# A change to a kernel

A Trainium2 kernel in raw Bass for eight cores. Each change is traced through the code before it is run; then its result is given, and at the end why.

## The inputs

From the reference program:

~~~python
D_MODEL = 1024
BATCH = 8
SEQ = 4096
DEPTH = 1
CHUNK = 64
D_MIX = D_MODEL
EPS = 1e-6
NEG_INF = -1e30
ATTN_WIDTH = D_MIX // 2
ATTN_HEAD_DIM = 64
ATTN_Q_HEADS = ATTN_WIDTH // ATTN_HEAD_DIM
ATTN_KV_HEADS = 2
ATTN_GROUP = ATTN_Q_HEADS // ATTN_KV_HEADS
WINDOW = 128
WINDOW_CHUNKS = WINDOW // CHUNK
ROPE_THETA = 10000.0
HGRN_WIDTH = D_MIX - ATTN_WIDTH
HGRN_EXPAND = 128
HGRN_HEADS = HGRN_WIDTH // HGRN_EXPAND
HGRN_KEY_DIM = HGRN_EXPAND
HGRN_VAL_DIM = HGRN_WIDTH // HGRN_HEADS
D_FF = 2816
FFN_RES_WEIGHT = 0.5
N_SUBLAYERS = 3
N_MOD = 3 * N_SUBLAYERS
PROJ_WIDTHS = (ATTN_WIDTH, ATTN_KV_HEADS * ATTN_HEAD_DIM, ATTN_KV_HEADS * ATTN_HEAD_DIM,
               HGRN_WIDTH, HGRN_WIDTH, HGRN_WIDTH, HGRN_WIDTH)
PROJ_OFFSETS = tuple(int(o) for o in np.cumsum(PROJ_WIDTHS)[:-1])
D_PROJ = int(sum(PROJ_WIDTHS))
kernel_name = "hybrid_swa_sink_hgrn2_macaron_block"
def setup_inputs(seed: int = 0) -> dict:
    key = jax.random.key(seed)
    ks = jax.random.split(key, 16)
    f32 = jnp.float32
    x = jax.random.normal(ks[0], (BATCH, SEQ, D_MODEL), f32)
    c = jax.random.normal(ks[1], (BATCH, D_MODEL), f32)
    offset = jax.random.randint(ks[2], (BATCH, 1), 0, 64, dtype=jnp.int32) * CHUNK
    positions = (offset + jnp.arange(SEQ, dtype=jnp.int32)[None, :]).astype(jnp.int32)
    w_cond = jax.random.normal(ks[3], (DEPTH, D_MODEL, N_MOD * D_MODEL), f32) * (0.5 * D_MODEL ** -0.5)
    b_cond = jax.random.normal(ks[4], (DEPTH, N_MOD * D_MODEL), f32) * 0.01
    norm_pre = 1.0 + 0.02 * jax.random.normal(ks[5], (DEPTH, N_SUBLAYERS, D_MODEL), f32)
    norm_post = 1.0 + 0.02 * jax.random.normal(ks[6], (DEPTH, N_SUBLAYERS, D_MODEL), f32)
    ffn_w_in = jax.random.normal(ks[7], (DEPTH, 2, D_MODEL, 2 * D_FF), f32) * (D_MODEL ** -0.5)
    ffn_w_out = jax.random.normal(ks[8], (DEPTH, 2, D_FF, D_MODEL), f32) * (D_FF ** -0.5)
    w_mix_in = jax.random.normal(ks[9], (DEPTH, D_MODEL, D_PROJ), f32) * (D_MODEL ** -0.5)
    w_mix_out = jax.random.normal(ks[10], (DEPTH, D_MIX, D_MODEL), f32) * (D_MIX ** -0.5)
    attn_sinks = jax.random.normal(ks[11], (DEPTH, ATTN_Q_HEADS), f32)
    hgrn_lb_logits = 1.0 + 0.1 * jax.random.normal(ks[12], (DEPTH + 1, HGRN_WIDTH), f32)
    hgrn_gnorm = 1.0 + 0.02 * jax.random.normal(ks[13], (DEPTH, HGRN_VAL_DIM), f32)
    return {"x": x, "c": c, "positions": positions, "w_cond": w_cond, "b_cond": b_cond,
            "norm_pre": norm_pre, "norm_post": norm_post, "ffn_w_in": ffn_w_in,
            "ffn_w_out": ffn_w_out, "w_mix_in": w_mix_in, "w_mix_out": w_mix_out,
            "attn_sinks": attn_sinks, "hgrn_lb_logits": hgrn_lb_logits, "hgrn_gnorm": hgrn_gnorm}
~~~

## The kernel

This version passes the check below. Parts that the changes do not touch are left out, as marked.

~~~python
import numpy as np
from contextlib import ExitStack
import ml_dtypes
import concourse.bass as bass
import concourse.mybir as mybir
from concourse.bass_utils import run_bass_kernel_spmd
F32 = mybir.dt.float32
BF16 = mybir.dt.bfloat16
I32 = mybir.dt.int32
AF = mybir.ActivationFunctionType
ALU = mybir.AluOpType
AX = mybir.AxisListType
S = 4096
D = 1024
DFF = 2816
NF = DFF // 128
TB = 512
# ... lines 18 to 23 left out
NCHUNK = 34
OUT_SPLIT = ((0, 2), (2, 6), (6, 10), (10, 14), (14, 18), (18, 22))
MG = dict(F=0, V=1, G=2, Y=3, Q=4, K=5, O0=6, O1=7)
MGW = dict(F=512, V=512, G=512, Y=512, Q=512, K=256, O0=512, O1=512)
# ... lines 28 to 30 left out
LAST = NJ - 1
# ... lines 32 to 40 left out
for _j in range(NJ):
    if NBK[_j] == 1:
        SEQ.append([(f, 0) for f in range(NF)])
    else:
        SEQ.append([(f, i) for i in range(2) for f in range(3)] + [(f, i) for f in range(3, NF) for i in range(2)])
# ... lines 46 to 49 left out
RI = {}
# ... lines 51 to 54 left out
        for _i in range(NBK[_j]):
            for _t in range(4):
                OI[_j, _n, _i, _t] = len(OI) + 1
    for _i in range(NBK[_j]):
        for _t in range(4):
            RI[_j, _i, _t] = len(RI) + 1
CI = {}
for _j in range(NJ):
    for _n, _i, _c in STEPS[_j]:
        if _i == NBK[_j] - 1 and _c < 5 and not (_j == LAST and _n == 1):
            CI[_j, _n, _c] = len(CI) + 1
NORMS = [("F", 0, 0), ("F", 0, 1), ("F", 1, 0), ("F", 1, 1), ("F", 2, 0)]
for _j in range(2, LAST):
    if next_mixer(_j) is not None:
        NORMS.append(("M", next_mixer(_j)))
    NORMS.append(("F", _j + 1, 0))
NQ = {key: q for q, key in enumerate(NORMS)}
MODS = [1, 0, 2, 4, 3, 5, 7, 6, 8]
MI = {v: i for i, v in enumerate(MODS)}
MOD_SUM = {}
MOD_PE = {}
MOD_FIN = {}
for _v, _sums, _pe, _fin in (
# ... lines 78 to 87 stand in the diff
    MOD_FIN[_fin] = _v
PE_AT = dict(qk=(0, 11), qkT=(3, 11), sc=(4, 11), pv=(6, 11), feat=(6, 11), k2T=(7, 11), st=(8, 11), rs=(9, 11), ro=(12, 11),
             cat=(48, 2), mo=(49, 2), F=(50, 2))
# ... lines 91 to 111 stand in the diff
    return 2 * tile + kb
class Land:
    def __init__(self, h):
        self.h = h
        self.n = 0
    def next(self):
        self.n += 1
        return self.h, 16 * self.n
def build():
    nc = bass.Bass("TRN2", target_bir_lowering=False)
    def din(name, shape, dt=F32):
        return nc.dram_tensor(name, shape, dt, kind="ExternalInput").ap()
    x_d = din("x", [S, D])
    ccol_d = din("ccol", [128, 8])
    pos_d = din("pos", [128, NT], I32)
    wcond_d = din("w_cond", [9, 128, 8, D])
    bcol_d = din("b_col", [128, 9, 8])
    brow_d = din("b_row", [128, 3, D])
    npre_d = din("npre", [128, 3, 8])
    npost_d = din("npost", [128, 3, D])
    wf_d = din("w_ffn", [2, NCHUNK, 128, 2048])
    wm_d = din("w_mix", [8, 128, 4096])
    sinks_d = din("sinks", [128, 8])
# ... lines 135 to 140 left out
    out_d = nc.dram_tensor("out", [S, D], F32, kind="ExternalOutput").ap()
    x1_d = nc.dram_tensor("x1s", [S, D], F32).ap()
    x2_d = nc.dram_tensor("x2s", [S, D], F32).ap()
    rope_d = nc.dram_tensor("rope_s", [128, 2, NT * 32], F32).ap()
    wf_s = nc.dram_tensor("wf_s", [2, NCHUNK, 128, 2048], BF16).ap()
    wm_s = nc.dram_tensor("wm_s", [8, 128, 4096], BF16).ap()
    with ExitStack() as es:
        V, A, G_, P, SP = nc.vector, nc.scalar, nc.gpsimd, nc.tensor, nc.sync
# ... lines 149 to 155 left out
        s_cT, s_yo = sem("cat_transposed"), sem("mix_out")
# ... lines 157 to 159 left out
        s_yt, s_ee, s_xx, s_k2, s_sb = sem("y_tanh"), sem("exp_b"), sem("exp_minus_b"), sem("k2_moved"), sem("state_moved")
# ... lines 161 to 163 left out
        s_ff, s_gu, s_gs, s_scan = sem("forget"), sem("g_silu"), sem("g_scaled"), sem("log_cumsum")
        s_rope, s_den, s_cat = sem("rope"), sem("attn_den"), sem("attn_cat")
        s_q1, s_qt, s_dec, s_kt, s_x2, s_k2t = sem("q_silu"), sem("q_tilde"), sem("decay"), sem("k_tilde"), sem("x_decay"), sem("k2")
        s_st, s_scm, s_red, s_reps, s_cat2 = sem("state"), sem("scores_masked"), sem("rec_sumsq"), sem("rec_eps"), sem("rec_cat")
        s_ym, s_yeps, s_yres = sem("mix_scaled"), sem("mix_eps"), sem("mix_res")
# ... lines 169 to 172 left out
        d_wm, d_wf1 = sem("cast_wm"), sem("cast_wf1")
# ... lines 174 to 180 left out
        d_om = [Land(sem("om%d" % i)) for i in range(4)]
# ... lines 182 to 193 left out
        def at(name, shape, dt, off):
            n = 1
            for x in shape[1:]:
                n *= x
            n *= 2 if dt is BF16 else 4
            assert base + off + n <= limit, (name, base + off + n, limit)
            return nc.alloc_sbuf_tensor_at(name, shape, dt, offset=base + off)
        def take(name, shape, dt):
# ... lines 202 to 205 left out
            t = at(name, shape, dt, pos[0])
# ... lines 207 to 223 left out
        Gt = take("G", [128, 3, D], BF16)
        fw = [take("fw%d" % i, [128, 2048], BF16) for i in range(5)]
        act0 = take("act", [128, NF, TB], BF16)
        hF = take("hF", [128, 8, TB], BF16)
        xin = [take("xin%d" % i, [128, D], F32) for i in range(2)]
        xn = [take("xn%d" % i, [128, D], BF16) for i in range(4)]
        ob = [take("ob%d" % i, [128, D], F32) for i in range(4)]
        xre = [take("xre%d" % i, [128, D], F32) for i in range(2)]
# ... lines 232 to 234 left out
        R = pos[0]
# ... lines 236 to 240 left out
        lb = take("lnf", [128, 4, TB], F32)
        gs = take("gs", [128, 4, 512], BF16)
        gu = take("gu", [128, 512], F32)
        ta = take("ta", [128, TB], F32)
        ee = take("ee", [128, TB], F32)
        xx = take("xx", [128, TB], F32)
        qt = take("qt", [128, 2, TB], BF16)
        kt = take("kt", [128, TB], BF16)
        k2T = take("k2T", [128, TB], BF16)
        dec = take("dec", [128, 4, 8], F32)
        qkT = [take("qkT%d" % i, [128, 640], BF16) for i in range(3)]
        qkr = take("qkr", [128, 640], BF16)
        vbe = [take("vbe%d" % i, [128, 2, 65], BF16) for i in range(3)]
        PTs = take("PTs", [128, 2, 2, 512], BF16)
        cat_off = pos[0]
        cat = take("cat", [128, 4, D], BF16)
        catT = take("catT", [128, 8, 128], BF16)
        Sf = take("Sf", [128, 7, 128], F32)
        Sb = take("Sb", [128, 8, 128], BF16)
        carry = take("carry", [128, 4, 128], F32)
        k2 = take("k2c", [128, 4, 128], BF16)
        scm = [take("scm%d" % i, [128, 4, 128], BF16) for i in range(2)]
        cs = take("cs", [128, 2, 128], F32)
        dn = [take("dn%d" % i, [128, 2, 8], F32) for i in range(2)]
        ost = [take("ost%d" % i, [128, 8], F32) for i in range(2)]
# ... lines 266 to 273 stand in the diff
        fw.append(at("fw5", [128, 2048], BF16, R + 45056))
        acc = at("acc", [128, D], F32, R + 49152)
        brow = at("brow", [128, D], F32, R + 53248)
        npo = at("npo", [128, D], F32, R + 57344)
        rc = at("rc", [128, NT, 32], F32, R + 61440)
        act1 = at("act2", [128, NF, TB], BF16, R + 65536)
        ob2_off = R + 88064
        for i in range(4):
            ob.append(at("obb%d" % i, [128, D], F32, ob2_off + 4096 * i))
        ang, rr, kf, mk_ = (at(nm, [128, NT, 32], F32, ob2_off + 4096 * i) for i, nm in enumerate(("ang", "rr", "kf", "mk_")))
        tail = R + 104448
        posf = at("posf", [128, NT], F32, tail)
        posi = at("posi", [128, NT], I32, tail + 128)
        invf = at("invf", [128, 32], F32, tail + 256)
        ccol = at("ccol", [128, 8], F32, tail + 384)
        lbl = at("lbl", [128, 2, 4], F32, tail + 416)
        lbt = at("lbt", [128, 4], F32, tail + 448)
        fwe = [at("fwe%d" % i, [128, 2048], BF16, R + 4096 * i) for i in range(12)]
        hFs, acts = (hF, hF2), (act0, act1)
        MIX_END = MIX_LAG + NB
        FW = {}
        PREV = {}
        in_slot = {}
# ... lines 297 to 323 left out
        def released(j, c):
            if c < NF:
                return s_up, GI[j, c, NBK[j] - 1]
            n, ci = divmod(c - NF, 6)
            return (s_chunk, CI[j, n, ci]) if ci < 5 else (s_out, OI[j, n, NBK[j] - 1, 3])
        XIN = {}
# ... lines 330 to 335 left out
        XRE = {}
# ... lines 337 to 341 left out
        for n, key in enumerate(order):
# ... lines 343 to 346 left out
            if was is None:
                free = (s_xn, 8)
            elif was[0] == "O":
                free = (s_yres, was[1] * 4 + was[2] + 1)
            else:
                free = (s_ores, RI[was[1], was[2] // 4, was[2] % 4])
            XRE[key] = (xre[n % 2],) + d_xre[n % 2].next() + free
        OB = {}
        X1S = {}
        X2S = {}
# ... lines 357 to 367 left out
        for T in range(NT):
            X2S[T] = d_om[T % 4].next()
        MW = {}
# ... lines 371 to 378 left out
        def pe():
# ... lines 380 to 407 left out
            def gate(j, f, i, p):
                gi = GI[j, f, i]
                h = hFs[i]
                wt, land, value = FW[j, f]
                w3 = wt[:].rearrange("p (k c) -> p k c", c=256)
                P.wait_ge(land, value)
# ... lines 414 to 451 left out
            def out_chunk(j, n, i, ci, half):
                f0, f1 = OUT_SPLIT[ci]
                wt, land, value = FW[j, NF + n * 6 + ci]
                if half == 0:
                    P.wait_ge(land, value)
                    if n == 0:
                        P.wait_ge(s_act, GI[j, f1 - 1, i])
                for tt in (2 * half, 2 * half + 1):
                    if ci == 0:
                        out_free(j, n, i, tt)
                    for f in range(f0, f1):
                        mt = P.matmul(bank(tt), lhsT=acts[i][:, f, tt * 128:(tt + 1) * 128], rhs=wt[:, (f - f0) * 512:(f - f0 + 1) * 512],
                                      start=(f == 0), stop=(f == NF - 1))
# ... lines 465 to 468 left out
            def out_tile(j, tt):
                out_free(j, 1, 0, tt)
                for ci, (f0, f1) in enumerate(OUT_SPLIT):
                    wt, land, value = FW[j, NF + 6 + ci]
                    P.wait_ge(land, value)
                    for f in range(f0, f1):
                        mt = P.matmul(bank(tt), lhsT=acts[0][:, f, tt * 128:(tt + 1) * 128], rhs=wt[:, (f - f0) * 512:(f - f0 + 1) * 512],
                                      start=(f == 0), stop=(f == NF - 1))
                mt.then_inc(s_out, 1)
            def feat(b, m, name, c, done):
                wt, land, value = MW[m, name]
                P.wait_ge(land, value)
# ... lines 481 to 483 left out
            def tokn(b, m, name, tt, done):
                wt, land, value = MW[m, name]
                P.wait_ge(land, value)
# ... lines 487 to 489 left out
            def qk_proj(m, tt):
                wq, land, value = MW[m, "Q"]
                P.wait_ge(land, value)
                wk, land, value = MW[m, "K"]
                P.wait_ge(land, value)
# ... lines 495 to 499 left out
            def qk_T(T):
                P.wait_ge(s_rope, 6 * (T + 1))
# ... lines 502 to 533 left out
            def state_add(C):
# ... lines 535 to 538 left out
                for t in range(4):
                    for a in range(2):
                        mt = P.matmul(bank(X0 + a)[:, t * 128:(t + 1) * 128], lhsT=k2[a * 64:(a + 1) * 64, t, :],
# ... lines 542 to 563 left out
            def cat_T(T):
# ... lines 565 to 567 left out
                mt.then_inc(s_cT, 1)
            def mix_out(T):
                P.wait_ge(s_cc, T + 1)
                for n, name in enumerate(("O0", "O1")):
                    wt, land, value = MW[T // 4, name]
                    P.wait_ge(land, value)
# ... lines 574 to 721 left out
        def actp():
# ... lines 723 to 727 left out
            A.activation(out=ca[:], in_=ccol[:], func=AF.Tanh, scale=0.5).then_inc(s_misc_a, 1)
            def x_square(q, tt):
                t, land, value = XIN[q, tt]
                A.wait_ge(land, value)
# ... lines 732 to 734 left out
            def h_move(q, dcs, h, k):
                for dc in dcs:
# ... lines 737 to 739 left out
                    A.activation(out=h[:, dc, :], in_=bank16(b)[:, i * 512:(i + 1) * 512], func=AF.Identity,
                                 scale=a_col[:, k, dc:dc + 1], bias=sh_col[:, k, dc:dc + 1]).then_inc(s_hev, 1)
            def gate_tanh(j, f, i, p):
# ... lines 743 to 748 left out
                A.activation(out=tg[(gi - 1) % 2][:], in_=bank(2 * (p % 2)), func=AF.Tanh, scale=0.5).then_inc(s_tanh, 1)
            def out_square(j, n, i, tt):
                k = OI[j, n, i, tt]
                A.wait_ge(s_out, k)
                if k > 2:
                    A.wait_ge(s_osq, k - 2)
                A.activation(out=tg[k % 2][:], in_=bank(tt), func=AF.Square,
                             accum_out=est[(RI[j, i, tt] - 1) % 8][:, n:n + 1]).then_inc(s_osq, 1)
            def before(j, h):
                m, mn = mixer_of(j), next_mixer(j)
                if m is not None:
                    T0 = 4 * m
                    if h in (0, 2):
                        g_tanh(T0 + 2 + h // 2)
                    t = WHEN.get(("act", "sq", h))
                    if t is not None:
                        T = T0 + t
                        A.wait_ge(s_oo, T + 1)
                        A.wait_ge(s_gs, T0 + 4)
                        if T:
                            A.wait_ge(s_red, T)
                        A.activation(out=osq[:], in_=bank(Y1), func=AF.Square).then_inc(s_sq, 1)
                    t = WHEN.get(("act", "vb", h))
                    if t is not None:
                        T = T0 + t
# ... lines 774 to 790 stand in the diff
                        for kb in ((0, 1) if T else (1,)):
                            A.wait_ge(s_sc, exi(T, kb))
                            parts = ((0, 128, 0, 64), (64, 128, 64, 128)) if kb == 0 else ((0, 64, 0, 64), (0, 128, 64, 128))
                            b = X0 if kb == 0 else Y0
                            for p0, p1, q0, q1 in parts:
                                mt = A.activation(out=PTs[p0:p1, :, kb, :].rearrange("p g (j t) -> p g j t", t=128)[:, :, :, q0:q1],
                                                  in_=bank(b, 2)[p0:p1].rearrange("p (g j t) -> p g j t", g=2, t=128)[:, :, :, q0:q1],
                                                  func=AF.Exp, scale=0.125, bias=negc[p0:p1, 0:1])
                            mt.then_inc(s_ex, 1)
                    t = WHEN.get(("act", "yt", h))
                    if t is not None:
                        T = T0 + t
                        A.wait_ge(s_py, T + 1)
                        if T:
                            A.wait_ge(s_qt, T)
                        A.activation(out=ta[:], in_=bank(Y0), func=AF.Tanh, scale=0.5).then_inc(s_yt, 1)
                    t = WHEN.get(("act", "k2", h))
                    if t is not None:
                        A.wait_ge(s_kT, T0 + t + 1)
                        A.activation(out=k2[:], in_=bank16(Y1)[:, 0:512].rearrange("p (t d) -> p t d", d=128), func=AF.Copy).then_inc(s_k2, 1)
                    t = WHEN.get(("act", "sb0", h))
                    if t is not None:
                        T = T0 + t
# ... lines 814 to 818 left out
                    t = WHEN.get(("act", "sb", h))
# ... lines 820 to 823 left out
                    if t is not None:
                        A.wait_ge(s_cT, T0 + t + 1)
# ... lines 826 to 833 left out
                if mn is not None:
                    t = WHEN.get(("act", "ft", h))
                    if t is not None:
                        C = 4 * mn + t
                        A.wait_ge(s_pf, C + 1)
                        if t:
                            A.wait_ge(s_ff, C)
                        elif C:
                            A.wait_ge(s_qt, C)
                        A.activation(out=ta[:], in_=bank(Y0), func=AF.Tanh, scale=0.5).then_inc(s_ft, 1)
                    t = WHEN.get(("act", "xsq", h))
                    if t is not None:
                        x_square(NQ["M", mn], t)
                kind, d0, d1 = ACT_H.get(h, (None, 0, 0))
                if kind == "M" and mn is not None:
                    h_move(NQ["M", mn], range(d0, d1), hM, 1)
                elif kind == "F" and j < LAST:
                    h_move(NQ["F", j + 1, 0], range(d0, d1), hF, 0 if JOBS[j + 1][0] == 0 else 2)
                if h in FSQ and j < LAST:
                    x_square(NQ["F", j + 1, 0], FSQ[h])
                if j < LAST and NBK[j + 1] == 2 and h in (60, 62, 64, 66):
                    x_square(NQ["F", j + 1, 1], (h - 60) // 2)
                if mn is not None:
                    if h in ACT_V:
                        tt = ACT_V[h]
                        A.wait_ge(s_pv, 4 * mn + tt + 1)
                        A.activation(out=vt[:, tt, :], in_=bank((Y1, Y0, X0, X1)[tt]), func=AF.Copy).then_inc(s_vc, 1)
# ... lines 861 to 868 stand in the diff
                    if h in ACT_G:
                        g_tanh(4 * mn + ACT_G[h])
            def g_tanh(n):
                tt = n % 4
                A.wait_ge(s_pg, n + 1)
                if tt:
                    A.wait_ge(s_gs, n)
                elif n:
                    A.wait_ge(s_red, n)
                A.activation(out=gu[:], in_=bank((Y1, Y0)[tt % 2]), func=AF.Tanh, scale=0.5).then_inc(s_gt, 1)
            def setup(j, f):
                if j == 0 and f == 7:
                    A.wait_ge(s_mc, 2)
                    A.activation(out=lbt[:], in_=lbt[:], func=AF.Tanh, scale=0.5).then_inc(s_misc_a, 1)
                    A.wait_ge(s_mc, 3)
                    A.activation(out=esink[:], in_=esink[:], func=AF.Exp).then_inc(s_misc_a, 1)
                if j == 0 and f == 9:
                    A.wait_ge(s_rt, 18)
                    A.activation(out=kf[:], in_=rc[:], func=AF.Sin).then_inc(s_misc_a, 1)
                    A.activation(out=ang[:], in_=rr[:], func=AF.Sin).then_inc(s_misc_a, 1)
            for tt in range(4):
                x_square(0, tt)
            A.wait_ge(s_modc, 2)
# ... lines 892 to 915 left out
        def dve():
# ... lines 917 to 923 left out
            def x_eps(q, tt):
# ... lines 925 to 927 left out
                V.tensor_scalar(out=t[:, 1:2], in0=t[:, 0:1], scalar1=D * EPS, scalar2=None, op0=ALU.add).then_inc(s_xeps, 1)
# ... lines 929 to 983 left out
            def out_scale(j, n, i, tt):
# ... lines 985 to 990 left out
                if n == 1:
                    e = est[(RI[j, i, tt] - 1) % 8]
                    V.tensor_scalar(out=e[:, 2:3], in0=e[:, 0:1], scalar1=e[:, 1:2], scalar2=D * EPS, op0=ALU.add, op1=ALU.add).then_inc(s_oeps, 1)
            def out_res(j, i, tt):
                o = OB[j, i, tt][0]
                e = est[(RI[j, i, tt] - 1) % 8]
                x, land, value, _, _ = XRE["R", j, 4 * i + tt]
                V.wait_ge(s_opw, RI[j, i, tt])
                V.wait_ge(land, value)
# ... lines 1000 to 1005 left out
            def scan(C):
                c = C % 4
                V.wait_ge(s_ln, C // 4 + 1)
                V.tensor_tensor_scan(out=lb[:, c, :], data0=rmask[:], data1=lb[:, c, :], initial=0.0, op0=ALU.mult, op1=ALU.add).then_inc(s_scan, 1)
            def rope(T):
                m, tt = divmod(T, 4)
                V.wait_ge(CS[m][0], CS[m][1])
                V.wait_ge(s_vb, T + 1)
                if T:
                    V.wait_ge(s_qt, T)
                cb = cs[:, 0, tt * 32:(tt + 1) * 32].unsqueeze(1).broadcast_to([128, 10, 32])
                sb = cs[:, 1, tt * 32:(tt + 1) * 32].unsqueeze(1).broadcast_to([128, 10, 32])
                qk3 = bank(X0, 2)[:, 0:640].rearrange("p (h d) -> p h d", d=64)
                o3 = qkr[:].rearrange("p (h d) -> p h d", d=64)
                n = 6 * T
                V.tensor_tensor(out=ra, in0=qk3[:, :, 0:32], in1=cb, op=ALU.mult).then_inc(s_rope, 1)
                V.tensor_tensor(out=rb, in0=qk3[:, :, 32:64], in1=sb, op=ALU.mult).then_inc(s_rope, 1)
                V.wait_ge(s_rope, n + 2)
                V.tensor_tensor(out=o3[:, :, 0:32], in0=ra, in1=rb, op=ALU.subtract).then_inc(s_rope, 1)
                V.wait_ge(s_rope, n + 3)
                V.tensor_tensor(out=ra, in0=qk3[:, :, 32:64], in1=cb, op=ALU.mult).then_inc(s_rope, 1)
                V.tensor_tensor(out=rb, in0=qk3[:, :, 0:32], in1=sb, op=ALU.mult).then_inc(s_rope, 1)
                V.wait_ge(s_rope, n + 5)
                V.tensor_tensor(out=o3[:, :, 32:64], in0=ra, in1=rb, op=ALU.add).then_inc(s_rope, 1)
            def attn_norm(T):
# ... lines 1031 to 1038 stand in the diff
                                in1=esink[:].rearrange("p (b h) -> p b h", h=4), op=ALU.add).then_inc(s_den, 1)
                V.wait_ge(s_den, 2 * T + 1)
                V.reciprocal(out=d[:, 1, :], in_=d[:, 0, :]).then_inc(s_den, 1)
                V.wait_ge(s_den, 2 * T + 2)
                V.tensor_tensor(out=cat[:, tt, 0:512].rearrange("p (b h d) -> p b h d", h=4, d=64), in0=o4[:, :, :, 0:64],
                                in1=d[:, 1, :].rearrange("p (b h) -> p b h", h=4).unsqueeze(3).broadcast_to([128, 2, 4, 64]),
                                op=ALU.mult).then_inc(s_cat, 1)
            def q_tilde(C):
                V.wait_ge(s_yt, C + 1)
                V.scalar_tensor_tensor(out=ta[:], in0=ta[:], scalar=1.0, in1=bank(Y0), op0=ALU.add, op1=ALU.mult).then_inc(s_q1, 1)
                V.wait_ge(s_ee, C + 1)
                V.wait_ge(s_q1, C + 1)
                V.scalar_tensor_tensor(out=qt[:, C % 2, :], in0=ta[:], scalar=-QSC, in1=ee[:], op0=ALU.mult, op1=ALU.mult).then_inc(s_qt, 1)
            def decay(C):
                c = C % 4
                V.wait_ge(s_ee, C + 1)
                V.tensor_copy(out=dec[:, c, :], in_=ee[:].rearrange("p (n t) -> p n t", t=64)[:, :, 63]).then_inc(s_dec, 1)
                V.wait_ge(s_xx, C + 1)
                V.scalar_tensor_tensor(out=kt[:], in0=ff[:, c, :], scalar=1.0, in1=xx[:], op0=ALU.subtract, op1=ALU.mult).then_inc(s_kt, 1)
            def k2_make(C):
                c = C % 4
                V.wait_ge(s_kt, C + 1)
                V.tensor_tensor(out=xx[:].rearrange("p (n t) -> p n t", t=64), in0=xx[:].rearrange("p (n t) -> p n t", t=64),
                                in1=dec[:, c, :].unsqueeze(2).broadcast_to([128, 8, 64]), op=ALU.mult).then_inc(s_x2, 1)
                V.wait_ge(s_x2, C + 1)
                V.scalar_tensor_tensor(out=k2T[:], in0=ff[:, c, :], scalar=1.0, in1=xx[:], op0=ALU.subtract, op1=ALU.mult).then_inc(s_k2t, 1)
            def state(C):
# ... lines 1066 to 1068 left out
                    V.wait_ge(s_sb, 2 * C)
                else:
                    V.wait_ge(s_zero, 1)
                for n in range(8):
                    src = carry[:, c, :] if n == 0 else Sf[:, n - 1, :]
                    dst = carry[:, c, :] if n == 7 else Sf[:, n, :]
                    if n:
                        V.wait_ge(s_st, 8 * C + n)
                    if n == 7:
                        V.wait_ge(s_sb, 2 * C + 1)
                    V.scalar_tensor_tensor(out=dst, in0=src, scalar=dec[:, c, n:n + 1],
                                           in1=bank(X0 + n % 2)[:, (n // 2) * 128:(n // 2 + 1) * 128],
                                           op0=ALU.mult, op1=ALU.add).then_inc(s_st, 1)
            def mask(C):
                V.wait_ge(s_rs, C + 1)
                V.tensor_tensor(out=scm[C % 2][:], in0=bank(Y0).rearrange("p (t q) -> p t q", q=128),
                                in1=hmask[:].unsqueeze(1).broadcast_to([128, 4, 128]), op=ALU.mult).then_inc(s_scm, 1)
            def rec_sum(C):
                o = ost[C % 2]
                V.wait_ge(s_sq, C + 1)
                V.tensor_reduce(out=o[:, 0:4], in_=osq[:].rearrange("p (t e) -> p t e", e=128), axis=AX.X, op=ALU.add).then_inc(s_red, 1)
                V.wait_ge(s_red, C + 1)
                V.tensor_scalar(out=o[:, 4:8], in0=o[:, 0:4], scalar1=128 * EPS, scalar2=None, op0=ALU.add).then_inc(s_reps, 1)
# ... lines 1092 to 1103 stand in the diff
            def mix_res(T):
                x, land, value, _, _ = XRE["O", T // 4, T % 4]
                V.wait_ge(s_ypw, T + 1)
                V.wait_ge(land, value)
                V.wait_ge(s_ym, T + 1)
                V.scalar_tensor_tensor(out=om[T % 4], in0=om[T % 4], scalar=yst(T)[:, 2:3], in1=x[:], op0=ALU.mult, op1=ALU.add).then_inc(s_yres, 1)
            def forget(C):
                c = C % 4
                V.wait_ge(s_ft, C + 1)
                if C >= 4:
                    V.wait_ge(s_k2t, C - 3)
                V.tensor_scalar(out=ff[:, c, :], in0=ta[:], scalar1=c01[:, 1, c:c + 1], scalar2=c01[:, 0, c:c + 1],
                                op0=ALU.mult, op1=ALU.add).then_inc(s_ff, 1)
            def g_gate(n):
                tt = n % 4
                V.wait_ge(s_gt, n + 1)
                V.scalar_tensor_tensor(out=gu[:], in0=gu[:], scalar=1.0, in1=bank((Y1, Y0)[tt % 2]), op0=ALU.add, op1=ALU.mult).then_inc(s_gu, 1)
                V.wait_ge(s_gu, n + 1)
                if n >= 4 and tt == 0:
                    V.wait_ge(s_cat2, 4 * n)
                V.tensor_tensor(out=gs[:, tt, :].rearrange("p (c e) -> p c e", e=128), in0=gu[:].rearrange("p (c e) -> p c e", e=128),
                                in1=gnb[:].unsqueeze(1).broadcast_to([128, 4, 128]), op=ALU.mult).then_inc(s_gs, 1)
            def rope_tables(part):
# ... lines 1127 to 1163 left out
            def before(j, h):
                m, mn = mixer_of(j), next_mixer(j)
                if m is not None:
# ... lines 1167 to 1169 left out
                    if h == 0:
                        scan(T0)
                    t = WHEN.get(("dve", "rsum", h))
                    if t is not None:
                        rec_sum(T0 + t)
                    t = WHEN.get(("dve", "rcat", h))
                    if t is not None:
                        rec_cat(T0 + t)
                    t = WHEN.get(("dve", "rope", h))
                    if t is not None:
                        rope(T0 + t)
                    t = WHEN.get(("dve", "dec", h))
                    if t is not None:
                        decay(T0 + t)
                    t = WHEN.get(("dve", "k2", h))
                    if t is not None:
                        k2_make(T0 + t)
                    t = WHEN.get(("dve", "an", h))
                    if t is not None:
                        attn_norm(T0 + t)
                    t = WHEN.get(("dve", "qtl", h))
                    if t is not None:
                        q_tilde(T0 + t)
                    t = WHEN.get(("dve", "state", h))
                    if t is not None:
                        state(T0 + t)
                    t = WHEN.get(("dve", "mask", h))
                    if t is not None:
                        mask(T0 + t)
                    t = WHEN.get(("dve", "scan", h))
                    if t is not None and t < 3:
                        scan(T0 + t + 1)
# ... lines 1202 to 1231 left out
            def residuals(j, f):
                if j and f in RES_AT[NBK[j - 1]]:
                    k = RES_AT[NBK[j - 1]].index(f)
# ... lines 1235 to 1244 left out
            def mods(j, ph, s):
                if (j, ph, s) in MOD_SUM:
                    v, q = MOD_SUM[j, ph, s]
                    t, land, value = mod_land[v, q]
                    V.wait_ge(land, value)
# ... lines 1250 to 1329 left out
        def pool():
            def x_root(q, tt):
                n = 4 * q + tt
                G_.wait_ge(s_xeps, n + 1)
                t = st[n % 8][:, 1:2]
                G_.tensor_tensor(out=t, in0=t, in1=mhalf[:, 0:1], op=ALU.pow).then_inc(s_xpw, 1)
            def out_root(j, i, tt):
                n = RI[j, i, tt]
                G_.wait_ge(s_oeps, n)
                t = est[(n - 1) % 8][:, 2:3]
                G_.tensor_tensor(out=t, in0=t, in1=mhalf[:, 0:1], op=ALU.pow).then_inc(s_opw, 1)
            def rec_root(C):
                G_.wait_ge(s_reps, C + 1)
                t = ost[C % 2][:, 4:8]
                G_.tensor_tensor(out=t, in0=t, in1=mhalf[:, 0:4], op=ALU.pow).then_inc(s_rpw, 1)
            def mix_root(T):
                G_.wait_ge(s_yeps, T + 1)
                t = yst(T)[:, 2:3]
                G_.tensor_tensor(out=t, in0=t, in1=mhalf[:, 0:1], op=ALU.pow).then_inc(s_ypw, 1)
            def cast(c):
                t, land, _ = FW[0, c]
                if c < 6:
                    k = (5, 5, 6, 6, 7, 7)[c]
                    G_.wait_ge(d_stg[k].h, 16)
                    if c == 5:
                        G_.wait_ge(s_acc, 16)
                else:
                    free, value = released(0, c - 6)
                    G_.wait_ge(free, value)
                    G_.wait_ge(WB[c - 6][0], WB[c - 6][1])
                G_.dma_start(out=t[:, 0:width(c)], in_=wf_d[0, c, :, 0:width(c)]).then_inc(land, 16)
            def roots(j, h):
                m, mn = mixer_of(j), next_mixer(j)
                t = WHEN.get(("dve", "rsum", h))
                if m is not None and t is not None:
                    rec_root(4 * m + t)
                t = WHEN.get(("dve", "ms", h))
                if m is not None and t is not None:
                    mix_root(4 * m + t)
                t = WHEN.get(("dve", "xeps", h))
                if mn is not None and t is not None:
                    x_root(NQ["M", mn], t)
                if j < LAST:
                    if h - 1 in FSQ:
                        x_root(NQ["F", j + 1, 0], FSQ[h - 1])
                    if NBK[j + 1] == 2 and h in (60, 62, 64):
                        x_root(NQ["F", j + 1, 1], (h - 60) // 2)
            G_.wait_ge(s_setup, 2)
            for tt in range(4):
                x_root(0, tt)
            for c in range(6):
# ... lines 1381 to 1387 stand in the diff
                    if NBK[j] == 2 and j and p == 0:
                        x_root(NQ["F", j, 1], 3)
                    if i != NBK[j] - 1:
                        continue
                    roots(j, 2 * f)
                    roots(j, 2 * f + 1)
                    if j == 0 and f + 6 < NCHUNK:
# ... lines 1395 to 1404 stand in the diff
                        G_.wait_ge(OB[1, 1, s_][1], OB[1, 1, s_][2])
                    for t in vbe:
                        G_.memset(t[:], 1.0)
                    G_.memset(carry[:], 0.0)
                    G_.memset(PTs[:], 0.0).then_inc(s_zero, 1)
                for s, (nn, i, ci) in enumerate(STEPS[j]):
                    if NBK[j] == 1:
                        roots(j, 44 + 2 * s)
                        roots(j, 45 + 2 * s)
                    else:
                        roots(j, 44 + s)
                    if j == LAST and nn == 1:
                        out_root(j, 0, ci)
# ... lines 1418 to 1423 stand in the diff
                    G_.wait_ge(s_out, OI[1, 1, 0, 0])
                    G_.dma_start(out=wm_s[7], in_=wm_d[7]).then_inc(d_wm, 16)
        def sp():
            def load_x(q, tt):
                kind, blk = NORMS[q][0], None
                t, land, _ = XIN[q, tt]
                if kind == "M":
                    tile, src = NORMS[q][1] * 4 + tt, x1_d
                    SP.wait_ge(X1S[tile][0], X1S[tile][1])
                else:
                    fi, blks = JOBS[NORMS[q][1]]
                    tile, src = blks[NORMS[q][2]] * 4 + tt, (x_d, x2_d)[fi]
                    if fi:
                        SP.wait_ge(X2S[tile][0], X2S[tile][1])
                if q == 1:
                    SP.wait_ge(s_xn, tt + 1)
                elif q:
                    SP.wait_ge(s_xn, 4 + tt + 1 if q == 2 and tt < 2 else 4 * q + tt - 1)
                SP.dma_start(out=t[:], in_=src[tile * 128:(tile + 1) * 128, :]).then_inc(land, 16)
            def load_res(j, r):
                tile = JOBS[j][1][r // 4] * 4 + r % 4
                t, land, _, free, value = XRE["R", j, r]
                SP.wait_ge(free, value)
                SP.dma_start(out=t[:], in_=src_of(j)[0][tile * 128:(tile + 1) * 128, :]).then_inc(land, 16)
            def load_mres(m, tt):
                tile = 4 * m + tt
                t, land, _, free, value = XRE["O", m, tt]
                SP.wait_ge(free, value)
# ... lines 1452 to 1457 left out
            def store_mres(T):
                SP.wait_ge(s_yres, T + 1)
                SP.dma_start(out=x2_d[T * 128:(T + 1) * 128, :], in_=om[T % 4]).then_inc(X2S[T][0], 16)
            def load_w(j, c):
# ... lines 1462 to 1465 left out
                if was is not None:
                    free, value = released(was[0], was[1])
                    SP.wait_ge(free, value)
# ... lines 1469 to 1475 left out
                if (j, c) == (6, 0):
                    SP.wait_ge(d_wf1, 16 * 17)
                SP.dma_start(out=t[:, 0:width(c)], in_=wf_s[JOBS[j][0], c, :, 0:width(c)]).then_inc(land, 16)
# ... lines 1479 to 1525 left out
            for j in range(NJ):
                m, mn = mixer_of(j), next_mixer(j)
                for p, (f, i) in enumerate(SEQ[j]):
# ... lines 1529 to 1536 left out
                    if j == 0:
                        SP.wait_ge(FW[0, f][1], FW[0, f][2])
                        SP.dma_start(out=wf_s[0, f], in_=FW[0, f][0][:]).then_inc(WB[f][0], 16)
# ... lines 1540 to 1548 left out
                    if j:
                        ats = RES_AT[NBK[j - 1]]
# ... lines 1551 to 1569 left out
                for s, (n, i, ci) in enumerate(STEPS[j]):
                    k = s // NBK[j]
                    if s and not (j == LAST and n == 1):
                        n_, i_, ci_ = STEPS[j][s - 1]
                        was = (j, NF + 6 * n_ + ci_)
                    else:
                        i_, was = NBK[j] - 1, (j, NF - 1)
                    if i_ == NBK[j] - 1 and was in FOLLOWS and FOLLOWS[was][0] and not (j == LAST and n == 1):
                        load_w(*FOLLOWS[was])
                    if j == 0 and i == 0:
                        c = NF + 6 * n + ci
                        SP.wait_ge(FW[0, c][1], FW[0, c][2])
                        SP.dma_start(out=wf_s[0, c, :, 0:width(c)], in_=FW[0, c][0][:, 0:width(c)]).then_inc(WB[c][0], 16)
# ... lines 1583 to 1595 left out
                    if mn is not None:
# ... lines 1597 to 1605 left out
                        elif k == 10:
                            if mn == 0:
                                SP.wait_ge(d_ropest, 32)
                            else:
                                SP.wait_ge(s_rope, 6 * 4 * mn)
# ... lines 1611 to 1620 left out
            for tt in range(4):
                o, land, value, _ = OB[LAST, 0, tt]
# ... lines 1623 to 1640 left out
def _consts():
# ... lines 1642 to 1650 left out
    return dict(ident=ident, hmask=hm.astype(bf), rmask=rmask.astype(bf), invf=invf)
# ... lines 1652 to 1654 left out
def make_in_maps(x, c, positions, w_cond, b_cond, norm_pre, norm_post, ffn_w_in, ffn_w_out,
# ... lines 1656 to 1659 left out
    for fi in range(2):
        win = np.asarray(ffn_w_in[0, fi], f)
        wout = np.asarray(ffn_w_out[0, fi], f)
        for i in range(NF):
# ... lines 1664 to 1673 left out
    cols = dict(F=np.arange(1280, 1792), V=np.arange(1792, 2304), G=np.arange(2304, 2816), Y=np.arange(768, 1280), Q=qcols,
                K=np.arange(512, 768))
# ... lines 1676 to 1680 left out
    bc = np.asarray(b_cond[0], f).reshape(9, D)
    shared = dict(
        w_cond=np.ascontiguousarray(np.asarray(w_cond[0], f).reshape(8, 128, 9, D).transpose(2, 1, 0, 3)),
        b_col=np.ascontiguousarray(bc.reshape(9, 8, 128).transpose(2, 0, 1)),
        b_row=np.ascontiguousarray(np.broadcast_to(bc[[2, 5, 8]][None], (128, 3, D))),
        npre=np.ascontiguousarray(np.asarray(norm_pre[0], f).reshape(3, 8, 128).transpose(2, 0, 1)),
        npost=np.ascontiguousarray(np.broadcast_to(np.asarray(norm_post[0], f)[None], (128, 3, D))),
# ... lines 1688 to 1693 left out
    for b in range(8):
        m = dict(shared)
# ... lines 1696 to 1705 left out
~~~

## The check

Each version is built for the chip and then run in the instruction-level simulator with its race detector on. The run must end, and the outputs must be finite and agree with the reference within bounds. A version can fail by a data race, a semaphore race, a deadlock, NaN or inf, wrong values, a read of memory that it has not written, or a refusal by the build. The simulator fills memory that was never written with NaN and refuses most reads of bytes that still belong to an earlier tile.

## Change 1, to the kernel above

~~~diff
--- before.py
+++ after.py
@@ -78,10 +78,10 @@
         (2, [(0, "g", 8), (0, "g", 9), (0, "g", 10), (0, "g", 11)], (0, "g", 12), (0, "g", 13)),
         (4, [(0, "g", 16), (0, "g", 18), (0, "g", 20), (0, "o", 2)], (0, "o", 8), (0, "o", 9)),
         (3, [(0, "o", 12), (0, "o", 14), (0, "o", 16), (0, "o", 18)], (0, "o", 20), (0, "o", 21)),
-        (5, [(1, "g", 2), (1, "g", 3), (1, "g", 4), (1, "g", 5)], (1, "g", 6), (1, "g", 7)),
-        (7, [(1, "g", 8), (1, "g", 9), (1, "g", 10), (1, "g", 11)], (1, "g", 12), (1, "g", 13)),
-        (6, [(1, "g", 14), (1, "g", 15), (1, "g", 16), (1, "g", 17)], (1, "g", 18), (1, "g", 19)),
-        (8, [(1, "o", 2), (1, "o", 4), (1, "o", 6), (1, "o", 8)], (1, "o", 10), (1, "o", 11))):
+        (5, [(1, "g", 4), (1, "g", 6), (1, "g", 8), (1, "g", 10)], (1, "g", 11), (1, "g", 12)),
+        (7, [(1, "g", 13), (1, "g", 15), (1, "g", 17), (1, "g", 19)], (1, "g", 20), (1, "g", 21)),
+        (6, [(1, "o", 0), (1, "o", 3), (1, "o", 6), (1, "o", 9)], (1, "o", 10), (1, "o", 11)),
+        (8, [(1, "o", 12), (1, "o", 15), (1, "o", 18), (1, "o", 21)], (1, "o", 22), (1, "o", 23))):
     for _q, _at in enumerate(_sums):
         MOD_SUM[_at] = (_v, _q)
     MOD_PE[_pe] = _v
@@ -91,21 +91,22 @@
 PE_NORM = {44: ("M", (0, 1)), 45: ("M", (2,)), 46: ("M", (3,)), 57: ("F", (0,)), 58: ("F", (1,)), 59: ("F", (2, 3))}
 PE_V = {60: 0, 61: 1, 62: 2, 63: 3}
 PE_G = {64: 0, 65: 1, 67: 2}
-ACT_AT = dict(vb=(1, 11), qc=(4, 11), ee=(4, 11), ex=(5, 11), yt=(7, 11), k2=(8, 11), sb0=(8, 11), sb=(11, 11), sq=(13, 11),
+ACT_AT = dict(vb=(1, 11), qc=(4, 11), ee=(3, 11), ex=(5, 11), yt=(7, 11), k2=(8, 11), sb0=(8, 11), sb=(11, 11), sq=(13, 11),
               xsq=(5, 9), cc=(49, 2), ysq=(50, 2), ft=(51, 2))
 ACT_H = {45: ("M", 0, 4), 47: ("M", 4, 8), 58: ("F", 0, 2), 59: ("F", 2, 4), 60: ("F", 4, 8)}
 ACT_V = {61: 0, 62: 1, 63: 2, 64: 3}
 ACT_G = {65: 0, 66: 1}
-DVE_AT = dict(rope=(1, 11), an=(7, 11), qtl=(8, 11), dec=(5, 11), k2=(6, 11), state=(9, 11), scan=(10, 11), mask=(10, 11), rsum=(14, 11), rcat=(15, 11),
+DVE_AT = dict(rope=(1, 11), an=(7, 11), qtl=(8, 11), dec=(5, 11), k2=(6, 11), state=(9, 11), scan=(10, 11), mask=(10, 11), rsum=(13, 11), rcat=(14, 11),
               xeps=(6, 9), xn=(7, 9), forget=(52, 2), ms=(51, 2), mr=(53, 2))
 DVE_G = {66: 0, 67: 1}
 FSQ = {47: 0, 48: 1, 53: 2, 54: 3}
+CASTS = {2: (14, 24, 29), 3: (4, 11, 18, 25, 30), 4: (4, 11, 18, 25, 30), 5: (4, 11, 18, 25)}
 WHEN = {}
 for _at, _tab in (("pe", PE_AT), ("act", ACT_AT), ("dve", DVE_AT)):
     for _name, (_first, _dist) in _tab.items():
         for _t in range(4):
             WHEN[_at, _name, _first + _dist * _t] = _t
-RES_AT = {1: (0, 1, 3, 4), 2: (0, 1, 2, 3, 4, 5, 6, 7)}
+RES_AT = {1: (1, 7, 12, 18), 2: (0, 1, 2, 3, 4, 5, 6, 7)}
 def hev(q, dc):
     return dc + 1 if q == 0 else 4 + (q - 1) * 8 + dc + 1
 def exi(tile, kb):
@@ -266,8 +267,8 @@
         ra = ee[:, 0:320].rearrange("p (h d) -> p h d", d=32)
         rb = xx[:, 0:320].rearrange("p (h d) -> p h d", d=32)
         osq = gu
-        om = [lb[:, 2 * i:2 * i + 2, :].rearrange("p a t -> p (a t)") for i in range(2)]
-        om += [at("om%d" % i, [128, D], F32, cat_off + 4096 * i)[:] for i in range(2)]
+        om = [at("om0", [128, D], F32, cat_off)[:], lb[:, 0:2, :].rearrange("p a t -> p (a t)"),
+              lb[:, 2:4, :].rearrange("p a t -> p (a t)"), at("om3", [128, D], F32, cat_off + 4096)[:]]
         stg_off = (24576, 32768, 40960, 0, 8192, 16384, 65536, 73728)
         stg = [at("stg%d" % i, [128, 2, D], F32, R + o) for i, o in enumerate(stg_off)]
         hF2 = at("hF2", [128, 8, TB], BF16, R + 36864)
@@ -774,17 +775,18 @@
                         A.wait_ge(s_qk, T + 1)
                         A.activation(out=vbe[T % 3][:, :, 0:64], in_=bank(X1)[:, 128:256].rearrange("p (g d) -> p g d", d=64),
                                      func=AF.Copy).then_inc(s_vb, 1)
+                    t = WHEN.get(("act", "ee", h))
+                    if t is not None:
+                        T = T0 + t
+                        A.wait_ge(s_rope, 6 * T + 6)
+                        A.wait_ge(s_scan, T + 1)
+                        A.activation(out=ee[:], in_=lb[:, t, :], func=AF.Exp).then_inc(s_ee, 1)
+                        A.activation(out=xx[:], in_=lb[:, t, :], func=AF.Exp, scale=-1.0).then_inc(s_xx, 1)
                     t = WHEN.get(("act", "qc", h))
                     if t is not None:
                         T = T0 + t
                         A.wait_ge(s_qT, T + 1)
                         A.activation(out=qkT[T % 3][:], in_=bank16(X0)[:, 0:640], func=AF.Copy).then_inc(s_qc, 1)
-                    t = WHEN.get(("act", "ee", h))
-                    if t is not None:
-                        T = T0 + t
-                        A.wait_ge(s_scan, T + 1)
-                        A.activation(out=ee[:], in_=lb[:, t, :], func=AF.Exp).then_inc(s_ee, 1)
-                        A.activation(out=xx[:], in_=lb[:, t, :], func=AF.Exp, scale=-1.0).then_inc(s_xx, 1)
                     t = WHEN.get(("act", "ex", h))
                     if t is not None:
                         T = T0 + t
@@ -861,8 +863,8 @@
                     if h == 62:
                         A.wait_ge(s_ff, 4 * mn + 4)
                         if m is not None:
-                            A.wait_ge(X2S[4 * m][0], X2S[4 * m][1])
                             A.wait_ge(X2S[4 * m + 1][0], X2S[4 * m + 1][1])
+                            A.wait_ge(X2S[4 * m + 2][0], X2S[4 * m + 2][1])
                         for c in range(4):
                             mt = A.activation(out=lb[:, c, :], in_=ff[:, c, :], func=AF.Ln)
                         mt.then_inc(s_ln, 1)
@@ -1031,8 +1033,7 @@
                 tt = T % 4
                 d = dn[T % 2]
                 if T >= 4 and tt == 0:
-                    V.wait_ge(X2S[T - 2][0], X2S[T - 2][1])
-                    V.wait_ge(X2S[T - 1][0], X2S[T - 1][1])
+                    V.wait_ge(X2S[T - 4][0], X2S[T - 4][1])
                 V.wait_ge(s_at, T + 1)
                 o4 = bank(X0, 2).rearrange("p (b c) -> p b c", c=512)[:, :, 0:260].rearrange("p b (h e) -> p b h e", e=65)
                 V.tensor_tensor(out=d[:, 0, :].rearrange("p (b h) -> p b h", h=4), in0=o4[:, :, :, 64],
@@ -1092,12 +1093,16 @@
             def rec_cat(C):
                 c = C % 4
                 V.wait_ge(s_rpw, C + 1)
+                if C >= 4 and c == 0:
+                    V.wait_ge(X2S[C - 1][0], X2S[C - 1][1])
                 for t in range(4):
                     V.scalar_tensor_tensor(out=cat[:, t, 512 + c * 128:512 + (c + 1) * 128], in0=bank(Y1)[:, t * 128:(t + 1) * 128],
                                            scalar=ost[C % 2][:, 4 + t:5 + t], in1=gs[:, t, c * 128:(c + 1) * 128],
                                            op0=ALU.mult, op1=ALU.mult).then_inc(s_cat2, 1)
             def mix_scale(T):
                 V.wait_ge(s_ysq, T + 1)
+                if T % 4 == 0:
+                    V.wait_ge(s_cT, T + 2)
                 V.tensor_tensor(out=om[T % 4], in0=bank(X0, 2), in1=Gt[:, 1, :], op=ALU.mult).then_inc(s_ym, 1)
                 e = yst(T)
                 V.tensor_scalar(out=e[:, 2:3], in0=e[:, 0:1], scalar1=D * EPS, scalar2=None, op0=ALU.add).then_inc(s_yeps, 1)
@@ -1381,7 +1386,10 @@
                 cast(c)
             for tt in range(4):
                 x_root(1, tt)
-            n = 0
+            n = [0]
+            def cast_second():
+                G_.dma_start(out=wf_s[1, 2 * n[0]:2 * n[0] + 2], in_=wf_d[1, 2 * n[0]:2 * n[0] + 2]).then_inc(d_wf1, 16)
+                n[0] += 1
             for j in range(NJ):
                 m, mn = mixer_of(j), next_mixer(j)
                 for p, (f, i) in enumerate(SEQ[j]):
@@ -1395,10 +1403,9 @@
                         cast(f + 6)
                     if j == 1 and f % 3 == 2:
                         G_.dma_start(out=wm_s[f // 3], in_=wm_d[f // 3]).then_inc(d_wm, 16)
-                    if 2 <= j <= 5 and f % 4 == 2 and f < 20 and n < 17:
+                    if f in CASTS.get(j, ()):
                         G_.wait_ge(s_gate, GI[j, f, 0])
-                        G_.dma_start(out=wf_s[1, 2 * n:2 * n + 2], in_=wf_d[1, 2 * n:2 * n + 2]).then_inc(d_wf1, 16)
-                        n += 1
+                        cast_second()
                 if j == 2:
                     G_.wait_ge(s_up, GI[2, NF - 1, 0])
                     for s_ in (0, 1, 2, 3):
@@ -1418,6 +1425,10 @@
                     elif ci == 5 and nn == 1:
                         for tt in range(4):
                             out_root(j, i, tt)
+                    if NF + s in CASTS.get(j, ()):
+                        free, value = released(j, NF + s)
+                        G_.wait_ge(free, value)
+                        cast_second()
                     if j == 0 and i == 1 and NF + 6 * nn + ci + 6 < NCHUNK:
                         cast(NF + 6 * nn + ci + 6)
                 if j == 1:
~~~

### Trace

1. The hunks, in order.
 - MOD table: sums, PE step and finish of modulations 5, 7, 6, 8 move later in job 1, now ending at ("o",23).
 - Tables: `ee` 4→3, `rsum` 14→13, `rcat` 15→14, new `CASTS`, and `RES_AT[1]` becomes (1, 7, 12, 18).
 - `om`: om0 and om3 lie in `cat`, om1 and om2 in `lb`.
 - ACT: the `ee` block goes ahead of `qc`, with a new wait on `s_rope`.
 - ACT h=62: waits on X2S of tiles 4m+1 and 4m+2.
 - `attn_norm`: waits on X2S[T-4] only. `rec_cat`: new wait X2S[C-1]. `mix_scale`: new wait `s_cT >= T+2`.
 - Pool: `cast_second` with a counter list, issued at `CASTS` positions in the gate and out loops.

2. MOD table. Job 1 has two blocks, so it has 44 gate positions and 2·2·6 = 24 out steps, s = 0..23. The largest key, ("o",23), exists. Every key is distinct: sums g 4,6,8,10,13,15,17,19 and o 0,3,6,9,12,15,18,21; PE g 11, 20 and o 10, 22; finish g 12, 21 and o 11, 23. The four-sums, PE, finish order holds within each modulation, and modulations do not interleave. First uses: `Gt[:, 1, :]` in `mix_scale` and `a_col` slot 1 in `h_move(..., hM, 1)` belong to mixer jobs, from job 2 on; slot 2 serves the second FFN. The staging loads and PE bank of these steps stand in lines left out. Job 0 already places a PE step at ("o",20). No printed line contradicts the new places.

3. `ee` at h = 3, 14, 25, 36. `ra` is `ee[:, 0:320]` and `rb` is `xx[:, 0:320]`. Can the exp overwrite rope scratch still in use? Rope runs at h = 1, 12, 23, 34 and raises `s_rope` by 6 per tile. The wait `6 * T + 6` is met only after the sixth instruction, which itself follows a wait on `n + 5`. For T = 1 it is 12, exactly the end of that rope. Do older readers of `ee` and `xx` remain? `rope(T)` waits `s_qt >= T`, so `q_tilde(T-1)`, the last `ee` reader, is done. The final `xx` reader, `k2_make(T-1)` at h = 6, precedes `q_tilde` at h = 8 on VectorE, a strict FIFO by the Trainium skill's tensor-engine page. So both buffers are free.

4. Does the earlier ACT position close a cycle? ACT at h=3 needs rope (DVE h=1), which needs `s_vb` (ACT h=1), and a scan: scan(T0) at h=0, the others at h = 10, 21, 32, ahead of ee at 14, 25, 36. PE's qkT at h=3 wants the same `s_rope`; ACT then takes `qc` at h=4. No step waits on a later one.

5. `rsum` 13, 24, 35, 46 and `rcat` 14, 25, 36, 47. ACT `sq` is at 13, 24, 35, 46 and PE `ro` at 12, 23, 34, 45. `rec_sum` waits `s_sq`, and ACT's `sq` waits `s_oo` and `s_red >= T`: one chunk back. Pool's `roots` looks up the same `rsum` entry, so `rec_root` moves along; `rec_cat` waits `s_rpw`. At h=24 `xeps` also falls: Pool takes rec_root, then x_root; DVE's `rec_sum` is first in its `before`, so the order agrees. The last `rcat` at 47 precedes `cat_T` at 48.

6. `om` bytes. `cat` is 4 tiles × 2048 B; om0 covers bytes 0..4095 (tt 0, 1), om3 covers 4096..8191 (tt 2, 3). mix_scale(T0) at h=51 overwrites tt 0 and 1. `s_ysq` shows only cat_T(T0) done, and the added `s_cT >= T0+2` covers cat_T(T0+1), PE h=50. For om3 at h=57, `s_ysq` of T0+3 follows mix_out(T0+3), which waits `s_cc >= T0+4`, behind cat_T(T0+3); cat_T(T0+2) is earlier on PE. Both tiles are read.

7. Does that `s_cT` wait deadlock? PE at h=49 does mix_out(T0), at h=50 cat_T(T0+1) and the F projection. ACT's `cc` for T0 is at h=49. DVE stands at h=51 wanting PE h=50. The body of cat_T is left out in part, so what its waits are is not seen; its sources `s_cat` and `s_cat2` are finished by h=47. Nothing printed makes it depend on `s_ym` of T0.

8. om1 and om2 sit in `lb[:, 0:2]` and `lb[:, 2:4]`, written at h = 53 and 55. The last reads of `lb` are the exps at h=36; `q_tilde` and `decay` waited on `s_ee` and `s_xx`. The next write of `lb`, Ln at h=62, now waits on tiles 4m+1 and 4m+2, the matching stores. The second needs mix_res(T0+2) at h=57, five positions earlier; the store's SP position is left out.

9. Rewriting `cat` in the next mixer. attn_norm(T0) at h=7 writes tt 0: X2S[T-4] is om0's store. attn_norm(T0+1) at 18 hits tt 1, same store. The first touch of tt 2, 3 is rec_cat(T0) at h=14, all four t; its guard X2S[C-1] is tile 3 of the previous mixer, om3. attn_norm(T0+2) at 29 comes behind that on DVE. All covered; `d_om[T % 4]` keeps a semaphore per buffer, so a value 16·n cannot be met by another buffer's DMA.

10. `CASTS` counts 3+5+5+4 = 17, against the reader's `SP.wait_ge(d_wf1, 16 * 17)`; 2·17 = 34 = NCHUNK. Values below 22 use `GI[j, f, 0]`. Out values 24, 25, 29, 30 give s = 2, 3, 7, 8, i.e. ci = 2, 3, 1, 2, all below 5, so `released` looks up `CI[j, n, ci]`, present for single-block jobs 2..5. `n = [0]` is a list, legal in the closure; the out loop uses `nn`.

11. Could Pool's `s_chunk` waits stall roots someone needs? At s=3 roots up to h=51 are issued, and PE's chunk at s=3 covers h = 50, 51; at s=8 up to h=61. PE's chunk needs no later root. The last cast follows chunk 25 of job 5, whose weights were loaded before; (6,0) reuses a slot of a chunk near 28, so SP's wait comes after chunk 25 can finish.

12. `RES_AT[1]`: DVE's out_res from job 3 on falls at f = 1, 7, 12, 18. SP reads the same table (`ats = RES_AT[NBK[j - 1]]`), so loads may follow. The `xre` buffers alternate, R0..R3 then O0..O3, if `order` is so; that line is left out. O tiles are used at h=53 or later, past f=18 (h=36). x1 tiles for mixer norms appear to come from jobs several back. A blocked SP queue is possible if a left-out load_mres sits early; no printed line shows that.

13. Weighing: every alias moved has a wait naming its new occupant. The riskiest access is mix_scale's write of om0 over `cat` tiles 0 and 1, closed by `V.wait_ge(s_cT, T + 2)`. What stays open is in left-out lines, SP placement among them. The forecast is a pass.

Verdict before the run: it passes the check (chance of passing: 80 in 100).

### Result

The version passed the check.

## Why change 1 passed

A near version failed with a data race:

~~~text
RaceCondition: Single-core race (core 0)
WRITE(om0_134) without proper synchronization with prior op READ(cat_121) which is PE instruction #3773, but this WRITE is only synchronized with PE instructions through #3760.
Prior Instruction I-4857 :  PE Matmult out=[dt.bfloat16@psum_all_set+7680:[[8192, 128], [1, 128]]] in=[dt.bfloat16@ident_43_set:[[128, 128], [1, 128]], dt.bfloat16@cat_121_set+1536:[[4096, 128], [1, 128]]] start_tensor_calc=True stop_tensor_calc=True is_transpose=True tile_size=(128, 128) tile_position=(0, 0) 
[cut]
~~~

From that version to this one:

~~~diff
--- before.py
+++ after.py
@@ -107,5 +107,5 @@
         for _t in range(4):
             WHEN[_at, _name, _first + _dist * _t] = _t
-RES_AT = {1: (0, 1, 3, 4), 2: (0, 1, 2, 3, 4, 5, 6, 7)}
+RES_AT = {1: (1, 7, 12, 18), 2: (0, 1, 2, 3, 4, 5, 6, 7)}
 def hev(q, dc):
     return dc + 1 if q == 0 else 4 + (q - 1) * 8 + dc + 1
@@ -1102,4 +1102,6 @@
             def mix_scale(T):
                 V.wait_ge(s_ysq, T + 1)
+                if T % 4 == 0:
+                    V.wait_ge(s_cT, T + 2)
                 V.tensor_tensor(out=om[T % 4], in0=bank(X0, 2), in1=Gt[:, 1, :], op=ALU.mult).then_inc(s_ym, 1)
                 e = yst(T)
~~~

The easiest place to break is `om0`, which the change moves onto `cat` at `cat_off`. Its 4096 bytes per partition cover `cat` tiles 0 and 1, at 2048 bytes each. `mix_scale(T0)` writes it at h=51, while PE transposes tile 0 at h=48 and tile 1 at h=50 (`cat=(48, 2)`).

`V.wait_ge(s_ysq, T + 1)` reaches back only to the mix output of tile T0, at PE h=49. That says nothing of `cat_T(T0+1)`. The added `V.wait_ge(s_cT, T + 2)` does: the increment sits on the last transpose of that tile.

The near version lacks this wait. Its message names `WRITE(om0_134)` against a PE transpose reading `cat_121_set+1536`; in elements, 1536 = 1024 + 512 is column block 4 of tile 1. VectorE was synchronized through PE #3760, short of #3773. The printed writers of `om[0]` are `mix_scale(T0)` and, after it on VectorE, `mix_res(T0)`, so the first write without that order is the one in `mix_scale(T0)`. The other differing line, `RES_AT`, touches neither buffer.

In the earlier kernel the occupant of `cat` tiles 0 and 1 was `om[2]`, written at h=55 after a `s_ysq` that followed `cat_T(T0+2)` on PE, so both tiles were already read. The rule comes from the code and the message: an alias that a compute instruction writes needs a wait or an explicit drain covering every reader of its bytes.

The trace in hindsight. The forecast was right, and step 6 decided it: it saw that `s_ysq` covers only `cat_T(T0)` and that the added wait covers `cat_T(T0+1)`. The near run confirms step 6's reading of the hazard. The pass settles, for the simulator, step 7's doubt about a cycle through the `s_cT` wait and step 12's about a blocked SP queue. Step 2 rested on left-out staging lines, step 7 on the partly left-out body of `cat_T`, step 8 on the unseen SP position of the stores, and step 12 on the left-out `order`. In step 11, "a chunk near 28" was a guess, as the slot map is not printed. A chip run: not run.

To carry over. When a scratch buffer is moved onto another buffer's bytes, list every reader of all the tiles it covers, and check that the wait before its first write reaches the last of them, since an older wait may have covered only a later-written occupant.
